# A change to a kernel

A Trainium2 kernel in raw Bass. Each change is traced through the code before it is run; then its result is given, and at the end why.

## The inputs

From the reference program:

~~~python
D_MODEL = 1024
BATCH = 1
SEQ = 256
DEPTH = 1
D_MIX = D_MODEL
MOBA_HEADS = 8
MOBA_HEAD_DIM = 64
MOBA_WIDTH = MOBA_HEADS * MOBA_HEAD_DIM
MOBA_BLOCK = 256
MOBA_TOPK = 3
MOBA_QCHUNK = 128
ROPE_THETA = 500000.0
ROPE_DIM = MOBA_HEAD_DIM // 4
DN_HEADS = 4
DN_KEY_DIM = 128
DN_VAL_DIM = 128
DN_QK_WIDTH = DN_HEADS * DN_KEY_DIM
DN_WIDTH = DN_HEADS * DN_VAL_DIM
DN_CONV = 4
DN_CONV_CH = 2 * DN_QK_WIDTH + DN_WIDTH
DN_CHUNK = 64
IN_SPLITS = (MOBA_WIDTH, MOBA_WIDTH, MOBA_WIDTH, MOBA_WIDTH,
             DN_QK_WIDTH, DN_QK_WIDTH, DN_WIDTH, DN_WIDTH, DN_HEADS, DN_HEADS)
D_IN = sum(IN_SPLITS)
NORM_EPS = 1e-6
NEG_INF = -1e30
kernel_name = "hymba_moba_gated_deltanet_layer"
_drawn_inputs = setup_inputs
def setup_inputs(seed: int = 0) -> dict:
    key = jax.random.key(seed)
    ks = jax.random.split(key, 12)
    f32 = jnp.float32
    nrm = lambda k_, shape: jax.random.normal(k_, shape, f32)
    x = nrm(ks[0], (BATCH, SEQ, D_MODEL))
    c = nrm(ks[1], (BATCH, D_MODEL))
    ada_w = nrm(ks[2], (DEPTH, D_MODEL, 3 * D_MODEL)) * (0.5 * D_MODEL ** -0.5)
    ada_b = 0.01 * nrm(ks[3], (DEPTH, 3 * D_MODEL))
    pre_norm_w = 1.0 + 0.02 * nrm(ks[4], (DEPTH, D_MODEL))
    post_norm_w = 1.0 + 0.02 * nrm(ks[5], (DEPTH, D_MODEL))
    w_in = nrm(ks[6], (DEPTH, D_MODEL, D_IN)) * D_MODEL ** -0.5
    conv_w = nrm(ks[7], (DEPTH, DN_CONV, DN_CONV_CH)) * DN_CONV ** -0.5
    a_log = jnp.log(jax.random.uniform(ks[8], (DEPTH, DN_HEADS), f32, 1.0, 16.0))
    dt = jnp.exp(jax.random.uniform(ks[9], (DEPTH, DN_HEADS), f32, math.log(0.001), math.log(0.1)))
    dt_bias = dt + jnp.log(-jnp.expm1(-dt))
    dn_norm_w = 1.0 + 0.02 * nrm(ks[10], (DEPTH, DN_VAL_DIM))
    w_out = nrm(ks[11], (DEPTH, D_MIX, D_MODEL)) * D_MIX ** -0.5
    return {"x": x, "c": c, "ada_w": ada_w, "ada_b": ada_b, "pre_norm_w": pre_norm_w,
            "post_norm_w": post_norm_w, "w_in": w_in, "conv_w": conv_w, "a_log": a_log,
            "dt_bias": dt_bias, "dn_norm_w": dn_norm_w, "w_out": w_out}
def setup_inputs(seed=0):
    import zlib
    import numpy as np
    out = dict(_drawn_inputs(seed))
    spreads = {}
    factors = {'ada_b': 4.716, 'pre_norm_w': 6.122, 'post_norm_w': 22.603, 'dn_norm_w': 27.97}
    for name, (base, spread) in spreads.items():
        noise = np.random.default_rng([zlib.crc32(name.encode()), seed]).standard_normal(out[name].shape)
        drawn = base * np.exp(spread * noise) if base else spread * noise
        out[name] = __import__('jax').numpy.asarray(drawn.astype(out[name].dtype))
    for name, factor in factors.items():
        out[name] = (out[name] * factor).astype(out[name].dtype)
    return out
~~~

## The kernel

This version passes the check below. Parts that the changes do not touch are left out, as marked.

~~~python
from contextlib import ExitStack
import numpy as np
import concourse.bass as bass
from concourse import mybir
F32 = mybir.dt.float32
F32R = mybir.dt.float32r
ACT = mybir.ActivationFunctionType
ALU = mybir.AluOpType
AX = mybir.AxisListType
P = 128
D = 1024
S = 256
NT = S // P
NK = D // P
AH, AD = 8, 64
AW = AH * AD
DH, DK = 4, 128
# ... lines 18 to 21 left out
NTH = NT * DH
MQ, MK, MV, MG = 0, AW, 2 * AW, 3 * AW
DQ, DZ, DBA = 4 * AW, 4 * AW + 3 * DW, 4 * AW + 4 * DW
NQKV = 3 * DW // P
# ... lines 26 to 33 stand in the diff
N1 = 2 * NK
N2 = 20
N3 = NK
HQ = 3 * DW // 2
GROUPS = [MQ, MK, MG, MV, MQ + 256, MK + 256, MV + 256, MG + 256, DZ, DZ + 256]
def build(nc, x, c, ada_w, ada_b, pre_w, post_w, w_in, conv_w, a_log, dt_bias, dnw, w_out, const, out):
    with ExitStack() as ctx:
        def sb(name, shape, dt=F32, into=ctx):
            return into.enter_context(nc.sbuf_tensor(name, shape, dt))
        def sem(name):
            return ctx.enter_context(nc.semaphore(name))
        bank = [ctx.enter_context(nc.psum_tensor(f"bank{b}", [P, 512], F32)) for b in range(8)]
        cst = sb("cst", [P, NCONST])
        ident = cst[:, C_ID:C_ID + P]
# ... lines 48 to 51 left out
        epsc = sb("epsc", [P, 2])
        sml = sb("sml", [P, 64])
# ... lines 54 to 62 left out
        stat = sb("stat", [P, 96])
        wba = sb("wba", [P, NK, 8])
        hhi = sb("hhi", [P, NK, S], F32R)
        hlo = sb("hlo", [P, NK, S], F32R)
# ... lines 67 to 93 left out
        with ExitStack() as e:
            xs = sb("xs", [P, NT, D], into=e)
# ... lines 96 to 98 left out
            hT = sb("hT", [P, NK, S], into=e)
            cv = sb("cv", [P, NQKV, S], into=e)
        def th_array(name):
            return sb(name, [P, NTH, P])
        kw, kd, vb = th_array("kw"), th_array("kd"), th_array("vb")
# ... lines 104 to 124 stand in the diff
        hi_done, lo_done, unit_done, group_ready = map(sem, ("hi_done", "lo_done", "unit_done", "group_ready"))
        qkv_ready, tap_done, conv_done, ctanh_done, silu_done, sq_done = map(
            sem, ("qkv_ready", "tap_done", "conv_done", "ctanh_done", "silu_done", "sq_done"))
        ba_ready, ba_abs, ba_ln, g_done, cum_ready, cum_copied, ssq_ready, lsq_done, cols_done, ecol_done = map(
            sem, ("ba_ready", "ba_abs", "ba_ln", "g_done", "cum_ready", "cum_copied", "ssq_ready", "lsq_done", "cols_done",
                  "ecol_done"))
# ... lines 131 to 140 stand in the diff
            sem, ("shuffled", "times_sin", "rope_done", "v_copied", "gtanh_done", "gate_done"))
# ... lines 142 to 149 stand in the diff
            return buf[:, n % SPL, 0:(HQ if n < N1 else UNIT)]
        def four(b):
            return bank[b][:, :].rearrange("p (h j) -> p h j", h=4)
        def two(b):
# ... lines 154 to 161 stand in the diff
        GQK = {0: (qT, 0), 1: (kT, 0), 4: (qT, 2), 5: (kT, 2)}
        GV = {3: 0, 6: 1}
        GG = {2: (gm, 0), 7: (gm, 2), 8: (gz, 0), 9: (gz, 2)}
# ... lines 165 to 180 left out
        def _(sp):
            for r0, n, src in ((R_C, 8, c.rearrange("a (r p) -> (a r) p", p=P)),
                               (R_SHIFT, 16, ada_b[:, 0:2 * D].rearrange("a (r p) -> (a r) p", p=P)),
                               (R_PRE, 8, pre_w.rearrange("a (r p) -> (a r) p", p=P)),
# ... lines 185 to 193 stand in the diff
                for hf in range(2):
                    for part in range(2):
                        src = ada_w[0, 4 * hf * P:(4 * hf + 4) * P, part * D + q * 256:part * D + (q + 1) * 256]
                        sp.dma_start(ada[q % 2][:, 4 * hf:4 * hf + 4, part * 256:(part + 1) * 256],
                                     src.rearrange("(k p) n -> p k n", p=P)).then_inc(ada_loaded[q % 2][hf], 16)
            def load_unit(n):
                if n >= RAW:
                    sp.wait_ge(lo_done, n - RAW + 1)
# ... lines 202 to 211 left out
                sp.dma_start(dst, src).then_inc(raw_loaded[n % RAW], 16)
            def load_gate(i):
                if i == 0:
                    sp.wait_ge(acc_done, 3)
                else:
                    sp.wait_ge(gate_acc, NK)
                for hf in range(2):
                    src = ada_w[0, 4 * hf * P:(4 * hf + 4) * P, 2 * D + i * 512:2 * D + (i + 1) * 512]
# ... lines 220 to 225 stand in the diff
            load_ada(2)
# ... lines 227 to 238 stand in the diff
                load_unit(n)
            load_gate(0)
            for n in range(N1 + 8, N1 + 15):
# ... lines 242 to 247 left out
            sp.wait_ge(gate_acc, 2 * NK)
            sp.dma_start(outb[:, 0, :], post_w[0].partition_broadcast(P)).then_inc(postw_loaded, 16)
            sp.dma_start(xres[:, :, :], x[0].rearrange("(t p) n -> p t n", p=P)).then_inc(xres_loaded, 16)
            for n in range(N1 + N2 + 3, N1 + N2 + N3):
                load_unit(n)
            for t in range(NT):
                for hf in range(2):
                    sp.wait_ge(y_done, 2 * t + hf + 1)
                    sp.dma_start(out[0, t * P:(t + 1) * P, hf * 512:(hf + 1) * 512],
                                 outb[:, t, hf * 512:(hf + 1) * 512]).then_inc(stored, 16)
            sp.wait_ge(stored, 16 * 2 * NT)
        @block.gpsimd
        def _(pool):
            pool.memset(accg[:, :], 0.0).then_inc(pool_init, 1)
# ... lines 262 to 293 stand in the diff
            def link(ins):
                steps[0] += 1
                ins.then_inc(act_step, 1)
                act.wait_ge(act_step, steps[0])
            def hi(n):
# ... lines 299 to 301 left out
                act.activation(split_u(whi, n), raw_u(n), ACT.Copy).then_inc(hi_done, 1)
            act.wait_ge(pcol_done, 1)
            act.activation(sml[:, 0:8], pcol[:, R_C:R_C + 8], ACT.Tanh, scale=0.5).then_inc(c_tanh, 1)
            for t in range(NT):
                act.wait_ge(x_loaded[t], 16)
# ... lines 307 to 314 stand in the diff
                act.wait_ge(xT_ready, b + 1)
                act.activation(xT[:, 2 * b:2 * b + 2, :], two(b), ACT.Copy).then_inc(xT_done, 1)
            def h_hi(q):
                act.wait_ge(h_done, q + 1)
                act.activation(hhi[:, 2 * q:2 * q + 2, :], hT[:, 2 * q:2 * q + 2, :], ACT.Copy).then_inc(hhi_done, 1)
# ... lines 320 to 329 left out
            def taps(m):
                act.wait_ge(qkv_ready, m + 1)
                for i in (PAIRS[m], PAIRS[m] + 1):
                    act.activation(cv[:, i, :], bank[i // 2][:, (i % 2) * S:(i % 2 + 1) * S], ACT.Copy,
                                   scale=convh[:, 3 * NQKV + i:3 * NQKV + i + 1]).then_inc(tap_done, 1)
# ... lines 335 to 344 left out
            def softplus():
                act.wait_ge(ba_abs, 1)
                link(act.activation(zz[:, 2:4, :], zz[:, 4:6, :], ACT.Exp, scale=-1.0))
                act.activation(zz[:, 4:6, :], zz[:, 2:4, :], ACT.Ln, bias=1.0).then_inc(ba_ln, 1)
                act.wait_ge(dab_loaded, 32)
                act.activation(dab[:, 4:8], dab[:, 4:8], ACT.Exp).then_inc(expa_done, 1)
            def norms():
                act.wait_ge(ssq_ready, 1)
                act.activation(lsq[:, 0, :], bank[6][:, 0:NTH], ACT.Ln, bias=epsc[:, 0:1]).then_inc(lsq_done, 1)
                act.activation(lsq[:, 1, :], bank[6][:, NTH:2 * NTH], ACT.Ln, bias=epsc[:, 1:2], scale=float(DK)).then_inc(lsq_done, 1)
            def factors():
                act.wait_ge(cols_done, 1)
                act.activation(ecol[:, :, :], cols[:, 0:3, :], ACT.Exp).then_inc(ecol_done, 1)
                act.activation(glx[:, :], gcs[:, 2 * NTH:], ACT.Exp).then_inc(ecol_done, 1)
            def decays(t):
                act.wait_ge(rows_ready, t + 1)
                act.activation(heads(qd, t), four(5), ACT.Exp).then_inc(rows_exp, 1)
# ... lines 362 to 373 stand in the diff
                act.activation(vt[:, :, i * 256:(i + 1) * 256], two(bank_of_group(u)), ACT.Copy).then_inc(v_copied, 1)
            def gate_tanh(i):
# ... lines 376 to 380 left out
                act.activation(th[:, i % 2, :], bank[bank_of_group(u)][:, :], ACT.Tanh, scale=0.5).then_inc(gtanh_done, 1)
            def probs(m):
# ... lines 383 to 385 left out
                for e in range(2):
                    for qt in range(NT):
                        i, o, w = 2 * (2 * m + e) + qt, qt * P, (qt + 1) * P
                        act.activation(pr[:, e, o:o + w], bank[ATT[e]][:, o:o + w], ACT.Exp, scale=AD ** -0.5,
                                       bias=stat[:, 16 + i:17 + i], accum_out=stat[:, 32 + i:33 + i]).then_inc(p_done, 1)
            def pT_copy(m):
# ... lines 392 to 394 left out
                for e in range(2):
                    act.activation(pT[:, e, :], bank[ATT[e]][:, 0:384], ACT.Copy).then_inc(pT_copied, 1)
            def heads_hi(m):
                act.wait_ge(oa_done, m + 1)
                act.activation(ohi[:, m, :], stg[:, m % 2, 0:S], ACT.Copy).then_inc(oa_hi, 1)
            def wT_copy(t):
                act.wait_ge(wT_ready, t + 1)
                act.activation(heads(wT, t), four(2 + 2 * t), ACT.Copy, scale=-1.0).then_inc(wT_copied, 1)
            def vnew_copy(n):
                act.wait_ge(vnew_ready, n + 1)
                r = slice((n % 2) * CHUNK, (n % 2 + 1) * CHUNK)
                act.activation(heads(vnew, n // 2)[r], four(2)[r], ACT.Copy).then_inc(vnew_copied, 1)
            def o_norm(t):
                act.wait_ge(o_ready, t + 1)
# ... lines 409 to 417 stand in the diff
            def y_norm(t):
                act.wait_ge(y_ready, t + 1)
                for hf in range(2):
                    if t >= 1 and hf == 0:
                        act.wait_ge(ysq_done, 2 * t)
# ... lines 423 to 430 stand in the diff
            softplus()
            conv_tanh(0)
# ... lines 433 to 459 left out
            pT_copy(0)
            v_copy(0)
# ... lines 462 to 491 stand in the diff
            hi(N1 + N2 + 1)
            wT_copy(0)
            wT_copy(1)
            hi(N1 + N2 + 2)
# ... lines 496 to 511 left out
        def _(dve):
            steps = [0]
            def link(ins):
                steps[0] += 1
                ins.then_inc(dve_step, 1)
                dve.wait_ge(dve_step, steps[0])
            dve.memset(ones[:, :], 1.0)
            dve.memset(epsc[:, 0:1], EPS)
            dve.memset(epsc[:, 1:2], DK * EPS).then_inc(dve_init, 1)
            dve.wait_ge(prow_turned, 1)
            dve.tensor_copy(pcol[:, :], bank[7][:, 0:NROWS]).then_inc(pcol_done, 1)
            dve.wait_ge(pcol_done, 1)
            dve.tensor_scalar(convh[:, :], pcol[:, R_CONV:], 0.5, None, ALU.mult)
            dve.tensor_scalar(dnwh[:, :], pcol[:, R_DNW:R_DNW + 1], 0.5, None, ALU.mult)
            dve.wait_ge(c_tanh, 1)
# ... lines 527 to 532 stand in the diff
                    dve.wait_ge(mod_ready, q - 1)
                for k in range(NK):
                    if k % 4 == 0:
                        dve.wait_ge(ada_loaded[q % 2][k // 4], 32 * (q // 2 + 1))
                    if k == 0:
                        ins = dve.tensor_scalar(a, ada[q % 2][:, k, :], sml[:, 24 + k:25 + k], None, ALU.mult)
                    else:
                        ins = dve.scalar_tensor_tensor(a, ada[q % 2][:, k, :], sml[:, 24 + k:25 + k], a, ALU.mult, ALU.add)
                    if k < NK - 1:
                        link(ins)
                    else:
                        ins.then_inc(acc_done, 1)
            def modulate(q):
                k2, b = slice(2 * q, 2 * q + 2), bank[6 + q % 2]
                dve.wait_ge(mod_ready, q + 1)
                dve.tensor_tensor(mod_b[:, k2], b[:, 0:2], pcol[:, R_SHIFT + 2 * q:R_SHIFT + 2 * q + 2], ALU.add)
                link(dve.tensor_tensor(sml[:, 32:34], b[:, 2:4], pcol[:, R_SCALE + 2 * q:R_SCALE + 2 * q + 2], ALU.add))
                dve.scalar_tensor_tensor(mod_a[:, k2], sml[:, 32:34], 1.0, pcol[:, R_PRE + 2 * q:R_PRE + 2 * q + 2],
                                         ALU.add, ALU.mult).then_inc(mod_read, 1)
                dve.wait_ge(mod_read, q + 1)
                dve.wait_ge(xT_done, q + 1)
# ... lines 554 to 564 stand in the diff
                    dve.wait_ge(tap_done, 2 * m + 2)
                    for j in range(1, 4):
                        w = convh[:, (3 - j) * NQKV + i:(3 - j) * NQKV + i + 1]
                        ins = dve.scalar_tensor_tensor(cv[:, i, j:], b[:, 0:S - j], w, cv[:, i, j:], ALU.mult, ALU.add)
# ... lines 569 to 571 left out
            def conv_silu(m):
                i = PAIRS[m]
                dve.wait_ge(ctanh_done, m + 1)
                dve.scalar_tensor_tensor(qkvs[:, i:i + 2, :], th[:, m % 2, :].rearrange("p (a s) -> p a s", a=2), 1.0, cv[:, i:i + 2, :],
                                         ALU.add, ALU.mult).then_inc(silu_done, 1)
            def gates_in():
                ba = bank[6][:, 0:16].rearrange("p (t n) -> p t n", t=NT)
                z = [zz[:, a, :].rearrange("p (t h) -> p t h", t=NT) for a in range(2)]
                dve.wait_ge(ba_ready, 1)
                dve.wait_ge(dab_loaded, 32)
                dve.tensor_scalar(z[0], ba[:, :, 0:4], -1.0, None, ALU.mult)
                link(dve.tensor_tensor(z[1], ba[:, :, 4:8], dab[:, 0:4].unsqueeze(1).to_broadcast([P, NT, DH]), ALU.add))
                dve.scalar_tensor_tensor(zz[:, 4:6, :], zz[:, 0:2, :], -1.0, zz[:, 0:2, :], ALU.mult, ALU.max).then_inc(ba_abs, 1)
# ... lines 585 to 604 left out
            def k_tokens(t):
# ... lines 606 to 608 left out
                dve.tensor_tensor(heads(kd, t), four(2 + t), over_cols(ecol[:, 1, t * DH:(t + 1) * DH]), ALU.mult).then_inc(ktok_used, 1)
            def v_tokens(t):
                dve.wait_ge(vtok_ready, t + 1)
                dve.tensor_tensor(heads(vb, t), four(4 + t), over_cols(ecol[:, 2, t * DH:(t + 1) * DH]), ALU.mult).then_inc(vtok_used, 1)
# ... lines 613 to 623 left out
            def decayed(t):
                dve.wait_ge(kk_ready, t + 1)
                dve.wait_ge(dec_done, 2 * t + 2)
                dve.tensor_tensor(heads(am, t), four(2), heads(dec[:, 0, :, :], t), ALU.mult).then_inc(a_done, 1)
# ... lines 628 to 648 stand in the diff
                dve.stream_shuffle(rot[:, 0, :], bank[bank_of_group(u)][:, :], [p ^ 8 if p < 16 else p for p in range(32)]).then_inc(shuffled, 1)
                link(dve.tensor_tensor(rot[:, 2, :].rearrange("p (a s) -> p a s", a=2), two(bank_of_group(u)),
                                       cst[:, C_COS:C_COS + S].unsqueeze(1).to_broadcast([P, 2, S]), ALU.mult))
# ... lines 652 to 654 left out
            def gate(i):
# ... lines 656 to 658 left out
                dve.scalar_tensor_tensor(dst[:, j:j + 2, :], th[:, i % 2, :].rearrange("p (a s) -> p a s", a=2), 1.0, two(bank_of_group(u)),
                                         ALU.add, ALU.mult).then_inc(gate_done, 1)
            def maxima(m):
# ... lines 662 to 669 left out
                dve.tensor_scalar(stat[:, 16 + 4 * m:20 + 4 * m], stat[:, 4 * m:4 * m + 4], -(AD ** -0.5), None, ALU.mult).then_inc(nmax_done, 1)
# ... lines 671 to 684 left out
            def heads_lo(m):
                dve.wait_ge(oa_hi, m + 1)
                dve.tensor_tensor(olo[:, m, :], stg[:, m % 2, 0:S], ohi[:, m, :].bitcast(F32), ALU.subtract).then_inc(oa_split, 1)
            def gate_sums(i, k0, k1):
# ... lines 689 to 691 left out
                for k in range(k0, k1):
                    if k % 4 == 0:
                        dve.wait_ge(ada_loaded[0][k // 4], 64 + 16 * (i + 1))
                    if k > 0:
                        dve.wait_ge(gate_acc, NK * i + k)
                    dve.scalar_tensor_tensor(a, ada0[:, k, :], sml[:, 24 + k:25 + k], a, ALU.mult, ALU.add).then_inc(gate_acc, 1)
            def gate_rows(i):
                dve.wait_ge(gate_ready, i + 1)
                dve.wait_ge(postw_loaded, 16)
                dve.tensor_tensor(accg[:, i * 512:(i + 1) * 512], bank[6][:, :], outb[:, 0, i * 512:(i + 1) * 512], ALU.mult).then_inc(gp_done, 1)
            def state_update(n):
                dve.wait_ge(state_ready, n + 1)
                for h in range(DH):
                    ins = dve.scalar_tensor_tensor(state[:, h, :], state[:, h, :], glx[:, n * DH + h:n * DH + h + 1], four(3)[:, h, :],
                                                   ALU.mult, ALU.add)
                ins.then_inc(state_done, 1)
            def o_sums(t):
# ... lines 709 to 715 stand in the diff
            def o_gate(t):
                dve.wait_ge(oT_ready, t + 1)
                dve.wait_ge(oa_split, 4)
                dve.scalar_tensor_tensor(stg[:, t, :].rearrange("p (h s) -> p h s", h=4), four(4 + t), dnwh[:, :], gz[:, :, t * P:(t + 1) * P],
                                         ALU.mult, ALU.mult).then_inc(odn_done, 1)
            def dn_lo(t):
                dve.wait_ge(odn_hi, t + 1)
                dve.tensor_tensor(olo[:, 4:8, t * P:(t + 1) * P], stg[:, t, :].rearrange("p (h s) -> p h s", h=4),
                                  ohi[:, 4:8, t * P:(t + 1) * P].bitcast(F32), ALU.subtract).then_inc(odn_split, 1)
# ... lines 725 to 731 stand in the diff
                    o = outb[:, t, hf * 512:(hf + 1) * 512]
# ... lines 733 to 738 stand in the diff
            conv(1)
            cum_copy()
# ... lines 741 to 761 left out
            decayed(1)
            v_tokens(0)
# ... lines 764 to 795 stand in the diff
            gate_rows(1)
            state_update(0)
# ... lines 798 to 810 left out
        def _(pe):
            def three(out, a, b, ia, ib, start, stop, skip=False):
                pe.matmul(out, a[0][ia], b[0][ib], start=start, stop=False, skip_group_check=skip)
                pe.matmul(out, a[1][ia], b[0][ib], start=False, stop=False, skip_group_check=skip)
# ... lines 815 to 821 stand in the diff
                for k in (2 * b, 2 * b + 1):
                    for t in range(NT):
                        ins = pe.transpose(bank[b][:, (k % 2) * S + t * P:(k % 2) * S + (t + 1) * P], xn[:, t, k * P:(k + 1) * P], ident)
                ins.then_inc(xT_ready, 1)
            def mod(q):
                pe.wait_ge(acc_done, q + 1)
                if q == 1:
                    pe.wait_ge(pcol_done, 1)
# ... lines 830 to 839 left out
            def qkv_products(k):
                pe.wait_ge(hlo_done, k // 2 + 1)
                if k == 0:
                    pe.wait_ge(xT_done, 4)
# ... lines 844 to 861 left out
            def half(j):
                u, n = j // 2, N1 + j
                b = bank_of_group(u)
                if j % 2 == 0:
# ... lines 866 to 869 left out
                    elif u - 2 in GQK:
                        pe.wait_ge(rope_done, ROPES.index(u - 2) + 1)
                    elif u - 2 in GV:
                        pe.wait_ge(v_copied, VS.index(u - 2) + 1)
                    else:
                        pe.wait_ge(gate_done, GATES.index(u - 2) + 1)
                pe.wait_ge(lo_done, n + 1)
                for kk in range(4):
                    k = 4 * (j % 2) + kk
                    for i in range(2):
# ... lines 880 to 885 left out
                        else:
                            ins = three(out, w_parts, h_parts, (slice(None), n % SPL, slice(kk * 256 + i * P, kk * 256 + (i + 1) * P)),
                                        (slice(None), k, slice(None)), start=(k == 0 and i == 0), stop=(k == NK - 1), skip=True)
                        if last and j % 2 == 0:
                            ins.then_inc(unit_done, 1)
                        if last and j % 2 == 1:
# ... lines 892 to 897 stand in the diff
                    pe.matmul(bank[6][:, t * DH:(t + 1) * DH], cst[:, C_TRI:C_TRI + P], gt, start=True, stop=True)
                    pe.matmul(bank[6][:, NTH + t * DH:NTH + (t + 1) * DH], cst[:, C_CHK:C_CHK + P], gt, start=True, stop=True)
                    for r in range(2):
                        o = 2 * NTH + (2 * t + r) * DH
# ... lines 902 to 937 left out
            def kk_products(t):
                if t == 0:
                    pe.wait_ge(ktok_used, 2)
                else:
                    pe.wait_ge(a_done, 2)
                for b, o in ((2, 4), (3, 0)):
                    for h in range(DH):
                        ins = pe.matmul(four(b)[:, h, :], qkvs[:, 4 + h, t * P:(t + 1) * P], qkvs[:, o + h, t * P:(t + 1) * P],
                                        start=True, stop=True)
# ... lines 947 to 980 stand in the diff
                    ins.then_inc(wT_ready, 1)
            def vnew_products(n):
                t, r = n // 2, slice((n % 2) * CHUNK, (n % 2 + 1) * CHUNK)
                pe.wait_ge(wT_copied, NT)
                pe.wait_ge(state_done, n + 1)
                if n >= 1:
                    pe.wait_ge(vnew_copied, n)
# ... lines 988 to 991 left out
                ins.then_inc(vnew_ready, 1)
# ... lines 993 to 996 left out
            def state_products(n):
                t, r = n // 2, slice((n % 2) * CHUNK, (n % 2 + 1) * CHUNK)
                pe.wait_ge(vnew_copied, n + 1)
# ... lines 1000 to 1102 left out
            pv(0)
            half(9)
            z_products(0)
# ... lines 1106 to 1134 stand in the diff
            x_products(5)
            gate_sum(1)
# ... lines 1137 to 1161 left out
def constants():
# ... lines 1163 to 1178 left out
    c[:, C_CHK:C_CHK + P] = same
    c[:, C_MA:C_MA + P] = np.where(same & (i > j), 1e30, -1e30)
    c[:, C_MQ:C_MQ + P] = np.where(same & (i <= j), 1e30, -1e30)
# ... lines 1182 to 1188 stand in the diff
    import concourse.bacc as bacc
    from concourse.bass_utils import run_bass_kernel_spmd
    nc = bacc.Bacc("TRN2", target_bir_lowering=False, num_devices=1)
# ... lines 1192 to 1201 left out
~~~

## The check

Each version is built for the chip and then run in the instruction-level simulator with its race detector on. The run must end, and the outputs must be finite and agree with the reference within bounds. A version can fail by a data race, a semaphore race, a deadlock, NaN or inf, wrong values, a read of memory that it has not written, or a refusal by the build. The simulator fills memory that was never written with NaN and refuses most reads of bytes that still belong to an earlier tile. The race detector takes semaphore waits and drains, with what follows from them, as order. Queue order serves between TensorE's matmuls and transposes, except in the row-tile case below; on another engine it does not order a compute instruction's write after an earlier compute instruction's read, whatever the distance. It also counts as data races, when nothing orders them, two engines on one PSUM bank and 32-partition quadrant, reads included; two matmuls from different row tiles of one tiling mode into one bank and quadrant; and two Pool instructions in which different Q7 cores both read or both write the same 16 partitions, the cores being counted from each operand's start partition. A wait on an engine's compute instruction covers its earlier compute instructions. Most reads of SBUF or PSUM bytes last written under another tensor's name are refused, padding included.

## Change 1, to the kernel above

~~~diff
--- before.py
+++ after.py
@@ -26,8 +26,9 @@
 R_C, R_SHIFT, R_SCALE, R_PRE, R_DNW, R_CONV = 0, 8, 16, 24, 32, 33
 NROWS = R_CONV + 4 * NQKV
 LEVELS = 6
-C_COS, C_SIN, C_ID, C_TRI, C_CHK, C_MA, C_MQ, C_CM, C_LV = 0, 256, 512, 640, 768, 896, 1024, 1152, 1408
-NCONST = C_LV + LEVELS * P
+HALF = P // 2
+C_ID, C_COS, C_SIN, C_TRI, C_CHK, C_MA, C_MQ, C_CM, C_LV = 0, 128, 384, 640, 768, 896, 1024, 1152, 1408
+NCONST = C_LV + LEVELS * HALF
 UNIT = 1024
 RAW = 5
 SPL = 4
@@ -104,21 +105,22 @@
         dec = sb("dec", [P, 2, NTH, P])
         am, qkd, qd = th_array("am"), th_array("qkd"), th_array("qd")
         ti, tt = th_array("ti"), th_array("tt")
-        zt, ml = th_array("zt"), th_array("ml")
-        wT, vnew = zt, kw
+        zt = sb("zt", [P, NTH, HALF])
+        wT, vnew = am, kw
         state = sb("state", [P, DH, P])
         on = sb("on", [P, DH, P])
         ada = [ada0, ada1]
         sq = dec[:, :, :, :].rearrange("p a b c -> p (a b c)").rearrange("p (i s) -> p i s", s=S)
-        prow_loaded, const_loaded, level_loaded, dab_loaded, wba_loaded = map(
-            sem, ("prow_loaded", "const_loaded", "level_loaded", "dab_loaded", "wba_loaded"))
+        prow_loaded, ident_loaded, const_loaded, dab_loaded, wba_loaded = map(
+            sem, ("prow_loaded", "ident_loaded", "const_loaded", "dab_loaded", "wba_loaded"))
         gbias_loaded, postw_loaded, xres_loaded, stored = map(sem, ("gbias_loaded", "postw_loaded", "xres_loaded", "stored"))
         x_loaded = [sem(f"x_loaded{t}") for t in range(NT)]
         ada_loaded = [[sem(f"ada_loaded{s}{h}") for h in range(2)] for s in range(2)]
         raw_loaded = [sem(f"raw_loaded{s}") for s in range(RAW)]
         dve_step, act_step = sem("dve_step"), sem("act_step")
-        pool_init, dve_init, prow_turned, pcol_done, c_tanh, sc_done, xms_done, xn_done, xT_ready, xT_done, expa_done = map(
-            sem, ("pool_init", "dve_init", "prow_turned", "pcol_done", "c_tanh", "sc_done", "xms_done", "xn_done", "xT_ready",
+        pool_init, tt_init, dve_init, prow_turned, pcol_done, c_tanh, sc_done, xms_done, xstd_done, xrstd_done, xn_done, xT_ready, xT_done, expa_done = map(
+            sem, ("pool_init", "tt_init", "dve_init", "prow_turned", "pcol_done", "c_tanh", "sc_done", "xms_done", "xstd_done",
+                  "xrstd_done", "xn_done", "xT_ready",
                   "xT_done", "expa_done"))
         acc_done, mod_ready, mod_read, h_done, hhi_done, hlo_done = map(
             sem, ("acc_done", "mod_ready", "mod_read", "h_done", "hhi_done", "hlo_done"))
@@ -131,10 +133,10 @@
         rows_ready, rows_exp, row_sums, dec_done, kk_ready, a_done, ktok_ready, ktok_used, vtok_ready, vtok_used, qd_done = map(
             sem, ("rows_ready", "rows_exp", "row_sums", "dec_done", "kk_ready", "a_done", "ktok_ready", "ktok_used",
                   "vtok_ready", "vtok_used", "qd_done"))
-        ml_done, z_ready, z_copied, x_ready, t_done, wT_ready, wT_copied = map(
-            sem, ("ml_done", "z_ready", "z_copied", "x_ready", "t_done", "wT_ready", "wT_copied"))
-        vnew_ready, vnew_copied, state_ready, state_done, o_ready, osq_done, oss_done, orstd_done, on_done = map(
-            sem, ("vnew_ready", "vnew_copied", "state_ready", "state_done", "o_ready", "osq_done", "oss_done", "orstd_done",
+        z_ready, z_masked, turned, ti_done, x_ready, t_done, wT_ready, wT_copied = map(
+            sem, ("z_ready", "z_masked", "turned", "ti_done", "x_ready", "t_done", "wT_ready", "wT_copied"))
+        vnew_ready, vnew_copied, state_ready, state_done, o_ready, osq_done, oss_done, ostd_done, on_done = map(
+            sem, ("vnew_ready", "vnew_copied", "state_ready", "state_done", "o_ready", "osq_done", "oss_done", "ostd_done",
                   "on_done"))
         oT_ready, odn_done, odn_hi, odn_split = map(sem, ("oT_ready", "odn_done", "odn_hi", "odn_split"))
         shuffled, times_sin, rope_done, v_copied, gtanh_done, gate_done = map(
@@ -142,8 +144,8 @@
         s_ready, nmax_done, p_done, pn_done, pT_ready, pT_copied, pv_ready, oa_done, oa_hi, oa_split = map(
             sem, ("s_ready", "nmax_done", "p_done", "pn_done", "pT_ready", "pT_copied", "pv_ready", "oa_done", "oa_hi",
                   "oa_split"))
-        gate_acc, gate_ready, gp_done, y_ready, ysq_done, ysum_done, yrstd_done, y_done = map(
-            sem, ("gate_acc", "gate_ready", "gp_done", "y_ready", "ysq_done", "ysum_done", "yrstd_done", "y_done"))
+        gate_acc, gate_ready, gp_done, y_ready, ysq_done, ysum_done, ystd_done, y_done = map(
+            sem, ("gate_acc", "gate_ready", "gp_done", "y_ready", "ysq_done", "ysum_done", "ystd_done", "y_done"))
         def raw_u(n):
             return raw[:, n % RAW, 0:(HQ if n < N1 else UNIT)]
         def split_u(buf, n):
@@ -154,8 +156,12 @@
             return bank[b][:, :].rearrange("p (a s) -> p a s", a=2)
         def heads(a, t):
             return a[:, t * DH:(t + 1) * DH, :]
-        def over_heads(col):
-            return cst[:, col:col + P].unsqueeze(1).to_broadcast([P, DH, P])
+        def odd(ap, l):
+            return ap.rearrange("p (n two b) -> p n two b", two=2, b=1 << l)[:, :, 1, :]
+        def heads_odd(a, t, l):
+            return heads(a, t).rearrange("p h (n two b) -> p (h n) two b", two=2, b=1 << l)[:, :, 1, :]
+        def halves(b, o):
+            return bank[b][:, o:o + DH * HALF].rearrange("p (h j) -> p h j", h=DH)
         def over_cols(ap):
             return ap.unsqueeze(2).to_broadcast([P, DH, P])
         BULK, ATT, YB = [7, 0], [1, 6], [[7, 0], [1, 6]]
@@ -185,9 +191,7 @@
                                (R_DNW, 1, dnw),
                                (R_CONV, 4 * NQKV, conv_w.rearrange("a j (i p) -> (a j i) p", p=P))):
                 sp.dma_start(prow[r0:r0 + n, :], src).then_inc(prow_loaded, 16)
-            sp.dma_start(cst[:, 0:C_LV], const[:, 0:C_LV]).then_inc(const_loaded, 16)
-            for t in range(NT):
-                sp.dma_start(xs[:, t, :], x[0, t * P:(t + 1) * P, :]).then_inc(x_loaded[t], 16)
+            sp.dma_start(ident, const[:, C_ID:C_ID + P]).then_inc(ident_loaded, 16)
             def load_ada(q):
                 if q >= 2:
                     sp.wait_ge(acc_done, q - 1)
@@ -220,6 +224,8 @@
                     sp.dma_start(ada0[:, 4 * hf:4 * hf + 4, :],
                                  src.rearrange("(k p) n -> p k n", p=P)).then_inc(ada_loaded[0][hf], 16)
             load_ada(0)
+            for t in range(NT):
+                sp.dma_start(xs[:, t, :], x[0, t * P:(t + 1) * P, :]).then_inc(x_loaded[t], 16)
             load_ada(1)
             for n in range(0, 4):
                 load_unit(n)
@@ -227,12 +233,12 @@
             for n in range(4, 8):
                 load_unit(n)
             load_ada(3)
+            sp.dma_start(cst[:, C_COS:], const[:, C_COS:]).then_inc(const_loaded, 16)
             sp.dma_start(dab[:, 0:4], dt_bias[0].partition_broadcast(P)).then_inc(dab_loaded, 16)
             sp.dma_start(dab[:, 4:8], a_log[0].partition_broadcast(P)).then_inc(dab_loaded, 16)
             sp.dma_start(wba[:, :, :], w_in[0, :, DBA:DBA + 8].rearrange("(k p) n -> p k n", p=P)).then_inc(wba_loaded, 16)
             for n in range(8, N1 + 2):
                 load_unit(n)
-            sp.dma_start(cst[:, C_LV:], const[:, C_LV:]).then_inc(level_loaded, 16)
             sp.wait_ge(pool_init, 1)
             sp.dma_start(accg[0:1, :], ada_b[:, 2 * D:3 * D]).then_inc(gbias_loaded, 16)
             for n in range(N1 + 2, N1 + 8):
@@ -262,32 +268,73 @@
             def lo(n):
                 pool.wait_ge(hi_done, n + 1)
                 pool.tensor_tensor(split_u(wlo, n), raw_u(n), split_u(whi, n).bitcast(F32), ALU.subtract).then_inc(lo_done, 1)
-            def level_mask(l):
-                for t in range(NT):
-                    if l == 0:
-                        pool.wait_ge(level_loaded, 16)
-                        pool.wait_ge(a_done, 2 * t + 1)
-                    else:
-                        pool.wait_ge(z_ready, NT * (l - 1) + t + 1)
-                        if l == 1:
-                            pool.wait_ge(t_done, 2 * t + 2)
-                    pool.tensor_tensor(heads(ml, t), heads(am, t), over_heads(C_LV + l * P), ALU.mult).then_inc(ml_done, 1)
+            def h_lo(q):
+                pool.wait_ge(hhi_done, q + 1)
+                k2 = slice(2 * q, 2 * q + 2)
+                pool.tensor_tensor(hlo[:, k2, :], hT[:, k2, :], hhi[:, k2, :].bitcast(F32), ALU.subtract).then_inc(hlo_done, 1)
+            def start_inverse():
+                pool.wait_ge(ident_loaded, 16)
+                pool.tensor_copy(tt[:, :, :], ident.unsqueeze(1).to_broadcast([P, NTH, P])).then_inc(tt_init, 1)
             def rope_sin(r):
+                pool.wait_ge(const_loaded, 16)
                 pool.wait_ge(shuffled, r + 1)
                 if r >= 1:
                     pool.wait_ge(rope_done, r)
                 pool.tensor_tensor(rot[:, 1, :].rearrange("p (a s) -> p a s", a=2), rot[:, 0, :].rearrange("p (a s) -> p a s", a=2),
                                    cst[:, C_SIN:C_SIN + S].unsqueeze(1).to_broadcast([P, 2, S]), ALU.mult).then_inc(times_sin, 1)
-            for n in range(N1 + 3):
-                lo(n)
-            for j in range(N2):
-                if j in (1, 3, 9, 12):
-                    rope_sin((1, 3, 9, 12).index(j))
-                if j in (8, 9, 11, 13, 15, 17):
-                    level_mask((8, 9, 11, 13, 15, 17).index(j))
-                lo(N1 + 3 + j)
-            for n in range(N1 + N2 + 3, N1 + N2 + N3):
-                lo(n)
+            start_inverse()
+            h_lo(0)
+            h_lo(1)
+            lo(0)
+            lo(1)
+            lo(2)
+            lo(3)
+            h_lo(2)
+            lo(4)
+            lo(5)
+            lo(6)
+            lo(7)
+            h_lo(3)
+            lo(8)
+            lo(9)
+            lo(10)
+            lo(11)
+            lo(12)
+            lo(13)
+            lo(14)
+            lo(15)
+            lo(N1 + 0)
+            lo(N1 + 1)
+            lo(N1 + 2)
+            lo(N1 + 3)
+            rope_sin(0)
+            lo(N1 + 4)
+            lo(N1 + 5)
+            rope_sin(1)
+            lo(N1 + 6)
+            lo(N1 + 7)
+            lo(N1 + 8)
+            lo(N1 + 9)
+            lo(N1 + 10)
+            lo(N1 + 11)
+            rope_sin(2)
+            lo(N1 + 12)
+            lo(N1 + 13)
+            lo(N1 + 14)
+            rope_sin(3)
+            lo(N1 + 15)
+            lo(N1 + 16)
+            lo(N1 + 17)
+            lo(N1 + 18)
+            lo(N1 + 19)
+            lo(N1 + N2 + 0)
+            lo(N1 + N2 + 1)
+            lo(N1 + N2 + 2)
+            lo(N1 + N2 + 3)
+            lo(N1 + N2 + 4)
+            lo(N1 + N2 + 5)
+            lo(N1 + N2 + 6)
+            lo(N1 + N2 + 7)
         @block.scalar
         def _(act):
             steps = [0]
@@ -307,8 +354,8 @@
                 act.activation(xn[:, t, :], xs[:, t, :], ACT.Square, accum_out=sml[:, 16 + t:17 + t]).then_inc(xms_done, 1)
             act.wait_ge(xms_done, 2)
             act.wait_ge(dve_init, 1)
-            link(act.activation(sml[:, 18:20], sml[:, 16:18], ACT.Ln, scale=1.0 / D, bias=epsc[:, 0:1]))
-            link(act.activation(sml[:, 20:22], sml[:, 18:20], ACT.Exp, scale=-0.5))
+            act.activation(sml[:, 18:20], sml[:, 16:18], ACT.Sqrt, scale=1.0 / D, bias=epsc[:, 0:1]).then_inc(xstd_done, 1)
+            act.wait_ge(xrstd_done, 1)
             for t in range(NT):
                 act.activation(xn[:, t, :], xs[:, t, :], ACT.Copy, scale=sml[:, 20 + t:21 + t]).then_inc(xn_done, 1)
             for b in range(4):
@@ -362,12 +409,10 @@
                 for a in range(2):
                     act.wait_ge(row_sums, 2 * t + a + 1)
                     act.activation(heads(dec[:, a, :, :], t), heads(dec[:, a, :, :], t), ACT.Exp).then_inc(dec_done, 1)
-            def z_copy(l):
+            def ti_copy(l):
                 for t in range(NT):
-                    act.wait_ge(z_ready, NT * l + t + 1)
-                    if l >= 2:
-                        act.wait_ge(x_ready, NT * (l - 2) + t + 1)
-                    act.activation(heads(zt, t), four(2 + 2 * t), ACT.Copy).then_inc(z_copied, 1)
+                    act.wait_ge(turned, NT * (l - 1) + t + 1)
+                    act.activation(heads(ti, t), four(3 + 2 * t), ACT.Copy).then_inc(ti_done, 1)
             def v_copy(i):
                 u = VS[i]
                 act.wait_ge(group_ready, u + 1)
@@ -409,9 +454,8 @@
                 act.wait_ge(gate_done, 4)
                 act.activation(th[:, t, :], bank[4 + t][:, :], ACT.Square).then_inc(osq_done, 1)
                 act.wait_ge(oss_done, t + 1)
-                link(act.activation(stat[:, 56 + 4 * t:60 + 4 * t], stat[:, 48 + 4 * t:52 + 4 * t], ACT.Ln, scale=1.0 / DK,
-                                    bias=epsc[:, 0:1]))
-                act.activation(stat[:, 64 + 4 * t:68 + 4 * t], stat[:, 56 + 4 * t:60 + 4 * t], ACT.Exp, scale=-0.5).then_inc(orstd_done, 1)
+                act.activation(stat[:, 56 + 4 * t:60 + 4 * t], stat[:, 48 + 4 * t:52 + 4 * t], ACT.Sqrt, scale=1.0 / DK,
+                               bias=epsc[:, 0:1]).then_inc(ostd_done, 1)
             def dn_hi(t):
                 act.wait_ge(odn_done, t + 1)
                 act.activation(ohi[:, 4:8, t * P:(t + 1) * P], stg[:, t, :].rearrange("p (h s) -> p h s", h=4), ACT.Copy).then_inc(odn_hi, 1)
@@ -423,8 +467,7 @@
                     act.activation(th[:, hf, :], bank[YB[t][hf]][:, :], ACT.Square,
                                    accum_out=sml[:, 40 + 2 * t + hf:41 + 2 * t + hf]).then_inc(ysq_done, 1)
                 act.wait_ge(ysum_done, t + 1)
-                link(act.activation(sml[:, 46 + t:47 + t], sml[:, 44 + t:45 + t], ACT.Ln, scale=1.0 / D, bias=epsc[:, 0:1]))
-                act.activation(sml[:, 48 + t:49 + t], sml[:, 46 + t:47 + t], ACT.Exp, scale=-0.5).then_inc(yrstd_done, 1)
+                act.activation(sml[:, 46 + t:47 + t], sml[:, 44 + t:45 + t], ACT.Sqrt, scale=1.0 / D, bias=epsc[:, 0:1]).then_inc(ystd_done, 1)
             taps(0)
             taps(1)
             hi(N1 + 1)
@@ -462,30 +505,30 @@
             hi(N1 + 10)
             hi(N1 + 11)
             heads_hi(0)
-            z_copy(1)
+            ti_copy(1)
             probs(1)
             hi(N1 + 12)
             hi(N1 + 13)
             pT_copy(1)
-            z_copy(2)
+            ti_copy(2)
             heads_hi(1)
             hi(N1 + 14)
             probs(2)
             hi(N1 + 15)
             v_copy(1)
             pT_copy(2)
-            z_copy(3)
+            ti_copy(3)
             hi(N1 + 16)
             gate_tanh(1)
             hi(N1 + 17)
             heads_hi(2)
-            z_copy(4)
+            ti_copy(4)
             probs(3)
             hi(N1 + 18)
             gate_tanh(2)
             pT_copy(3)
             hi(N1 + 19)
-            z_copy(5)
+            ti_copy(5)
             heads_hi(3)
             hi(N1 + N2)
             gate_tanh(3)
@@ -527,6 +570,9 @@
             link(dve.scalar_tensor_tensor(sml[:, 8:16], sml[:, 0:8], 1.0, pcol[:, R_C:R_C + 8], ALU.add, ALU.mult))
             dve.tensor_scalar(sml[:, 24:32], sml[:, 8:16], 0.5, None, ALU.mult).then_inc(sc_done, 1)
             dve.wait_ge(sc_done, 1)
+            def x_rstd():
+                dve.wait_ge(xstd_done, 1)
+                dve.reciprocal(sml[:, 20:22], sml[:, 18:20]).then_inc(xrstd_done, 1)
             def mod_sums(q):
                 a = acc[:, q % 2, :]
                 if q >= 2:
@@ -554,11 +600,6 @@
                 for k in (2 * q, 2 * q + 1):
                     ins = dve.tensor_scalar(hT[:, k, :], xT[:, k, :], mod_a[:, k:k + 1], mod_b[:, k:k + 1], ALU.mult, ALU.add)
                 ins.then_inc(h_done, 1)
-                dve.wait_ge(hhi_done, q + 1)
-                dve.tensor_tensor(hlo[:, k2, :], hT[:, k2, :], hhi[:, k2, :].bitcast(F32), ALU.subtract).then_inc(hlo_done, 1)
-            for q in range(4):
-                mod_sums(q)
-                modulate(q)
             def conv(m):
                 for i in (PAIRS[m], PAIRS[m] + 1):
                     b = bank[i // 2][:, (i % 2) * S:(i % 2 + 1) * S]
@@ -628,21 +669,26 @@
                 dve.tensor_tensor(heads(qkd, t), four(3), heads(dec[:, 1, :, :], t), ALU.mult).then_inc(a_done, 1)
                 dve.wait_ge(rows_exp, t + 1)
                 dve.tensor_tensor(heads(qd, t), heads(qd, t), qkvs[:, 0:4, t * P:(t + 1) * P], ALU.mult).then_inc(qd_done, 1)
-            def first_inverse():
+            def mask_z(l):
                 for t in range(NT):
-                    dve.wait_ge(z_ready, t + 1)
-                    dve.tensor_tensor(heads(tt, t), over_heads(C_ID), four(2 + 2 * t), ALU.subtract).then_inc(t_done, 1)
-                    dve.wait_ge(ml_done, t + 1)
-                    dve.tensor_tensor(heads(ti, t), over_heads(C_ID), heads(ml, t), ALU.subtract).then_inc(t_done, 1)
+                    dve.wait_ge(z_ready, NT * l + t + 1)
+                    ins = dve.tensor_tensor(heads(zt, t), halves(2 + 2 * t, 0),
+                                            cst[:, C_LV + l * HALF:C_LV + (l + 1) * HALF].unsqueeze(1).to_broadcast([P, DH, HALF]), ALU.mult)
+                    ins.then_inc(z_masked, 1)
+                    if l == 0:
+                        dve.wait_ge(z_masked, t + 1)
+                        dve.wait_ge(tt_init, 1)
+                        dve.tensor_tensor(heads_odd(tt, t, 0), heads_odd(tt, t, 0),
+                                          heads(zt, t).rearrange("p h (n b) -> p (h n) b", b=1), ALU.subtract).then_inc(t_done, 1)
             def merge(l):
                 for t in range(NT):
                     dve.wait_ge(x_ready, NT * (l - 1) + t + 1)
-                    if l < LEVELS - 1:
-                        dve.tensor_tensor(heads(ti, t), heads(ti, t), four(3 + 2 * t), ALU.subtract)
-                    dve.tensor_tensor(heads(tt, t), heads(tt, t), four(2 + 2 * t), ALU.subtract).then_inc(t_done, 1)
+                    x_t = halves(2 + 2 * t, DH * HALF).rearrange("p h (n b) -> p (h n) b", b=1 << l)
+                    dve.tensor_tensor(heads_odd(tt, t, l), heads_odd(tt, t, l), x_t, ALU.subtract).then_inc(t_done, 1)
             def rope(r):
                 u = ROPES[r]
                 dst, i = GQK[u]
+                dve.wait_ge(const_loaded, 16)
                 dve.wait_ge(group_ready, u + 1)
                 if r >= 1:
                     dve.wait_ge(times_sin, r)
@@ -709,7 +755,8 @@
                 dve.wait_ge(osq_done, t + 1)
                 dve.tensor_reduce(stat[:, 48 + 4 * t:52 + 4 * t], th[:, t, :].rearrange("p (h j) -> p h j", h=4), AX.X, ALU.add).then_inc(oss_done, 1)
             def o_scale(t):
-                dve.wait_ge(orstd_done, t + 1)
+                dve.wait_ge(ostd_done, t + 1)
+                link(dve.reciprocal(stat[:, 64 + 4 * t:68 + 4 * t], stat[:, 56 + 4 * t:60 + 4 * t]))
                 if t >= 1:
                     dve.wait_ge(oT_ready, t)
                 dve.tensor_tensor(on[:, :, :], four(4 + t), over_cols(stat[:, 64 + 4 * t:68 + 4 * t]), ALU.mult).then_inc(on_done, 1)
@@ -725,7 +772,8 @@
             def finish(t):
                 dve.wait_ge(ysq_done, 2 * t + 2)
                 dve.tensor_tensor(sml[:, 44 + t:45 + t], sml[:, 40 + 2 * t:41 + 2 * t], sml[:, 41 + 2 * t:42 + 2 * t], ALU.add).then_inc(ysum_done, 1)
-                dve.wait_ge(yrstd_done, t + 1)
+                dve.wait_ge(ystd_done, t + 1)
+                link(dve.reciprocal(sml[:, 48 + t:49 + t], sml[:, 46 + t:47 + t]))
                 dve.wait_ge(gp_done, 2)
                 dve.wait_ge(xres_loaded, 16)
                 for hf in range(2):
@@ -733,6 +781,15 @@
                     link(dve.scalar_tensor_tensor(o, bank[YB[t][hf]][:, :], sml[:, 48 + t:49 + t], accg[:, hf * 512:(hf + 1) * 512],
                                                   ALU.mult, ALU.mult))
                     dve.tensor_tensor(o, o, xres[:, t, hf * 512:(hf + 1) * 512], ALU.add).then_inc(y_done, 1)
+            mod_sums(0)
+            x_rstd()
+            modulate(0)
+            mod_sums(1)
+            modulate(1)
+            mod_sums(2)
+            modulate(2)
+            mod_sums(3)
+            modulate(3)
             gates_in()
             conv(0)
             gates_out()
@@ -764,32 +821,37 @@
             v_tokens(1)
             gate_sums(0, 0, 4)
             gated_heads(0)
-            first_inverse()
+            mask_z(0)
             maxima(1)
             rope(2)
             normalise(1)
             heads_lo(0)
             gate_sums(0, 4, 8)
+            mask_z(1)
             merge(1)
             gated_heads(1)
             rope(3)
             maxima(2)
             heads_lo(1)
             normalise(2)
+            mask_z(2)
             merge(2)
             gate_sums(1, 0, 4)
             gate(1)
             gated_heads(2)
+            mask_z(3)
             merge(3)
             heads_lo(2)
             maxima(3)
             gate_sums(1, 4, 8)
             normalise(3)
+            mask_z(4)
             merge(4)
             gate(2)
             gated_heads(3)
             heads_lo(3)
             gate_rows(0)
+            mask_z(5)
             merge(5)
             dve.memset(state[:, :, :], 0.0).then_inc(state_done, 1)
             gate(3)
@@ -815,7 +877,7 @@
                 return pe.matmul(out, a[0][ia], b[1][ib], start=False, stop=stop, skip_group_check=skip)
             w_parts, h_parts, o_parts = (whi, wlo), (hhi, hlo), (ohi, olo)
             pe.wait_ge(prow_loaded, 16 * 5)
-            pe.wait_ge(const_loaded, 16)
+            pe.wait_ge(ident_loaded, 16)
             pe.transpose(bank[7][:, 0:NROWS], prow[0:NROWS, :], ident[0:NROWS, 0:NROWS]).then_inc(prow_turned, 1)
             pe.wait_ge(xn_done, NT)
             for b in range(4):
@@ -892,6 +954,7 @@
                             ins.then_inc(group_ready, 1)
             def cum():
                 g = zz[:, 0, :]
+                pe.wait_ge(const_loaded, 16)
                 pe.wait_ge(g_done, 1)
                 for t in range(NT):
                     gt = g[:, t * DH:(t + 1) * DH]
@@ -947,34 +1010,36 @@
                 ins.then_inc(kk_ready, 1)
             def z_products(l):
                 for t in range(NT):
-                    pe.wait_ge(ml_done, NT * l + t + 1)
                     if l == 0:
                         pe.wait_ge(a_done, 4)
                         if t == 1:
                             pe.wait_ge(vtok_used, 1)
                     else:
-                        pe.wait_ge(t_done, 2 * NT + NT * (l - 2) + t + 1 if l >= 2 else 2 * t + 2)
+                        pe.wait_ge(t_done, NT * (l - 1) + t + 1)
                     for h in range(DH):
                         i = t * DH + h
-                        if l == 0:
-                            ins = pe.transpose(four(2 + 2 * t)[:, h, :], ml[:, i, :], ident)
-                        else:
-                            ins = pe.matmul(four(2 + 2 * t)[:, h, :], ml[:, i, :], tt[:, i, :], start=True, stop=True)
+                        ins = pe.matmul(halves(2 + 2 * t, 0)[:, h, :], am[:, i, :], odd(tt[:, i, :] if l >= 1 else ident, l),
+                                        start=True, stop=True)
                     ins.then_inc(z_ready, 1)
-            def x_products(l):
+            def t_turn(l):
                 for t in range(NT):
-                    pe.wait_ge(z_copied, NT * (l - 1) + t + 1)
+                    pe.wait_ge(t_done, NT * (l - 1) + t + 1)
                     if l == 1 and t == 1:
                         pe.wait_ge(vtok_used, 2)
                     for h in range(DH):
+                        ins = pe.transpose(four(3 + 2 * t)[:, h, :], tt[:, t * DH + h, :], ident)
+                    ins.then_inc(turned, 1)
+            def x_products(l):
+                for t in range(NT):
+                    pe.wait_ge(z_masked, NT * l + t + 1)
+                    pe.wait_ge(ti_done, NT * (l - 1) + t + 1)
+                    for h in range(DH):
                         i = t * DH + h
-                        if l < LEVELS - 1:
-                            pe.matmul(four(3 + 2 * t)[:, h, :], zt[:, i, :], ti[:, i, :], start=True, stop=True)
-                        ins = pe.matmul(four(2 + 2 * t)[:, h, :], ti[:, i, :], zt[:, i, :], start=True, stop=True)
+                        ins = pe.matmul(halves(2 + 2 * t, DH * HALF)[:, h, :], ti[:, i, :], zt[:, i, :], start=True, stop=True)
                     ins.then_inc(x_ready, 1)
             def w_products():
                 for t in range(NT):
-                    pe.wait_ge(t_done, 2 * NT + NT * (LEVELS - 2) + t + 1)
+                    pe.wait_ge(t_done, NT * (LEVELS - 1) + t + 1)
                     for h in range(DH):
                         i = t * DH + h
                         ins = pe.matmul(four(2 + 2 * t)[:, h, :], kw[:, i, :], tt[:, i, :], start=True, stop=True)
@@ -1106,29 +1171,34 @@
             scores(1)
             half(10)
             z_products(1)
+            t_turn(1)
             p_turn(1)
             half(11)
             x_products(1)
             pv(1)
             half(12)
             z_products(2)
+            t_turn(2)
             scores(2)
             half(13)
             x_products(2)
             p_turn(2)
             half(14)
             z_products(3)
+            t_turn(3)
             pv(2)
             half(15)
             x_products(3)
             half(16)
             z_products(4)
+            t_turn(4)
             scores(3)
             half(17)
             x_products(4)
             p_turn(3)
             half(18)
             z_products(5)
+            t_turn(5)
             pv(3)
             gate_sum(0)
             half(19)
@@ -1182,7 +1252,9 @@
     c[:, C_CM + P:C_CM + 2 * P] = np.where(j <= i, 0.0, -1e30)
     for l in range(LEVELS):
         b = 1 << l
-        c[:, C_LV + l * P:C_LV + (l + 1) * P] = (i // (2 * b) == j // (2 * b)) & (i // b % 2 == 1) & (j // b % 2 == 0)
+        q = np.arange(HALF)[None, :]
+        q = q // b * 2 * b + b + q % b
+        c[:, C_LV + l * HALF:C_LV + (l + 1) * HALF] = (i // (2 * b) == q // (2 * b)) & (i // b % 2 == 0)
     return c
 _INS = ["x", "c", "ada_w", "ada_b", "pre_norm_w", "post_norm_w", "w_in", "conv_w", "a_log", "dt_bias", "dn_norm_w", "w_out"]
 def kernel(**inputs):
~~~

### Trace

1. Hunks in order.
- Constants: `C_ID` moves to 0, `C_COS` to 128, `C_SIN` to 384; the level masks shrink to 64 columns each, so NCONST = 1408 + 384 = 1792.
- Buffers: `zt` becomes [P, 8, 64], `ml` goes, `wT` becomes `am`.
- Semaphores: `ident_loaded`, `tt_init`, `xstd_done`, `xrstd_done`, `z_masked`, `turned`, `ti_done`, `ostd_done` and `ystd_done` arrive; the `ml`, `z_copied`, `level_loaded`, `orstd_done` and `yrstd_done` ones go.
- Views: `odd`, `heads_odd`, `halves`.
- SP: the identity alone first, x after `load_ada(0)`, the remaining constants after `load_ada(3)`.
- Pool: `h_lo` and `start_inverse` are added, `level_mask` removed, the order unrolled.
- ACT: Sqrt replaces Ln/Exp; `ti_copy` replaces `z_copy`.
- DVE: reciprocals, `mask_z`, a new `merge`.
- PE: half-width Z and X in banks 2 and 4, `t_turn` in banks 3 and 5.
- `constants()`: new masks.

2. Constants. SP loads `cst[:, 0:128]` and later `cst[:, 128:]`; together they cover all 1792 columns. PE waits `ident_loaded` before its first transpose and `const_loaded` in `cum`. `rope` and `rope_sin` wait `const_loaded`. `mask_z(0)` reads `C_LV` with no wait of its own, but it waits `z_ready`, and PE issues `z_products(0)` after the constant wait in `cum`. The mask bytes are ordered by that chain.

3. Does the half-width algebra hold? `tt` holds T transposed. Z = am^T times the odd-block columns of `tt`. Column q of T^T has rows only in q's own b-block, so masking afterwards to even block rows of the same 2b block equals masking `am` first. At l=0 T is I, so `tt[odd] -= Z`. X = `ti`^T Z has columns only in odd blocks, so updating those columns is complete. For b=32, `heads_odd` has 4·2=8 groups of 32 and `x_t` also 8 groups of 32. For b=1 both have 256 groups of 1. Values close.

4. Counts. `t_done` is 2 after `mask_z(0)` and gains 2 for each merge. `z_products(1)`, t=0, waits 1; `z_products(5)`, t=1, waits 2·4+2=10, which is `merge(4)`; `w_products`, t=1, waits 12. `z_masked` for level 5, t=1, is 12. `ti_done` and `turned` for level 5 reach 10. All match their producers.

5. Banks 2 and 4. PE writes columns 0-255 for level l after `merge(l-1)` has read columns 256-511 of the same bank, by the `t_done` wait. X is written after `z_masked`, so the DVE read of Z has ended. Bank 3: `t_turn(l+1)` follows `t_done` of level l, hence `x_ready`, hence `ti_done`. Bank 5 at l=1 waits `vtok_used` 2. No collision in these lines.

6. SBUF reuse in the inverse. `mask_z(l)` overwrites `zt` after `z_ready` of level l, and PE completes the earlier `x_products` before that. `merge(l)` writes `tt` after `x_ready`, which follows `t_turn(l)` and `z_products(l)`. ACT writes `ti` after `turned`, later in PE order than the preceding X products. `wT = am` is written after `wT_ready`, later than the last PE read of `am`. Ordered.

7. Pool order. SP's `load_unit(7)` needs `lo_done` 3, and `load_ada(3)` stands behind it. Pool issues lo(0) to lo(3) before `h_lo(2)`, so `load_ada(3)` can follow; `h_lo(3)` comes after. The ACT order for `hi` and `h_hi` is left out. No printed cycle appears.

8. New early write: `start_inverse` runs `pool.wait_ge(ident_loaded, 16)` and then `pool.tensor_copy(tt[:, :, :], ...)`. Before the change `tt` was first written in `first_inverse`, long after the front end. Who else owns these bytes at the start? `xs`, `hT` and `cv` are entered into the inner `ExitStack() as e`, which closes before `th_array` is used. Leaving the context frees their space, and `kw` onward reuse it from the same base.

9. Offsets in KiB per partition: `kw` 0-4, `kd` 4-8, `vb` 8-12, `dec` 12-20, `am` 20-24, `qkd` 24-28, `qd` 28-32, `ti` 32-36, `tt` 36-40. In the inner scope `xs` is 0-8, then come three left-out lines, then `hT` (8) and `cv` (12). The printed three sum to 28, so any 12 KiB in the omitted lines puts 36-40 inside the scope. `xn` is [P, 2, 1024], 8 KiB, and `xT` is [P, 8, 256], 8 KiB; neither declaration is printed, and both serve only the front end. `ada1` (16 KiB) is likewise used only by the modulation, while `ada0` lives on for the gate. If those three are the omitted lines, they take 8-40 and `tt` covers the last 4 KiB of them.

10. Is any such overlap ordered? Suppose it is `ada1`: `load_ada(1)` waits on nothing from Pool. Suppose `xn` or `xT`: ACT waits `x_loaded` or `xT_ready`, neither of which follows a Pool write. Suppose `hT`: DVE's `modulate(0)` waits `mod_ready` and `xT_done`, again without Pool. `tt_init` is awaited only in `mask_z(0)`. So the Pool copy and those writes are unordered. Only for `cv` does an order exist, through `hlo_done`; there the identity would be overwritten, and the later read of `tt` would meet bytes last written under `cv`.

11. Other additions. The reciprocals wait `xstd_done`, `ostd_done` and `ystd_done`, and the dependent reads are fenced by `link` or `xrstd_done`. Sqrt is an ordinary table function; its budget is loose, but the Trainium skill's ScalarE page gives a measured 58 ULP maximum on [1,2). The `odd` moving operand is a plain three-dimensional free pattern in SBUF.

12. Weighing. The inverse's algebra, counts and bank use close. The riskiest access is the early `tt` initialisation into space shared with front-end buffers; its only wait is `ident_loaded`. The omitted declarations keep the exact partner unseen, but most layouts make it an unordered write against a front-end buffer, and the `cv` layout gives a refused read instead. A data race is the leading forecast; a pass needs an inner scope of at most 36 KiB.

Verdict before the run: it fails with a data race (chance of passing: 33 in 100).

### Result

The version read memory that it had not written, or went out of bounds.

~~~text
RuntimeError: Attempt to read data for sbuf tensor tt (id: 62) accessed memory that's potentially conflicting with
  - hT (line 43, 
~~~

## Trying a fix

Steps 8 to 10 found this: `tt` (id: 62) shares bytes with `hT`, whose later writes leave the early identity copy refused when read. The message is cut after `hT (line 43, `, so further owners may follow. The copy must follow all front-end use; `a_done` 4 supplies that.

~~~diff
--- before.py
+++ after.py
@@ -275,4 +275,5 @@
             def start_inverse():
                 pool.wait_ge(ident_loaded, 16)
+                pool.wait_ge(a_done, 4)
                 pool.tensor_copy(tt[:, :, :], ident.unsqueeze(1).to_broadcast([P, NTH, P])).then_inc(tt_init, 1)
             def rope_sin(r):
@@ -283,5 +284,4 @@
                 pool.tensor_tensor(rot[:, 1, :].rearrange("p (a s) -> p a s", a=2), rot[:, 0, :].rearrange("p (a s) -> p a s", a=2),
                                    cst[:, C_SIN:C_SIN + S].unsqueeze(1).to_broadcast([P, 2, S]), ALU.mult).then_inc(times_sin, 1)
-            start_inverse()
             h_lo(0)
             h_lo(1)
@@ -317,4 +317,5 @@
             lo(N1 + 9)
             lo(N1 + 10)
+            start_inverse()
             lo(N1 + 11)
             rope_sin(2)
~~~

`a_done` 4 follows every `modulate`, `h_lo` and convolution through the DVE and PE chains, so `tt` then owns its bytes, whether the neighbour was `hT` or `cv`. The new place lies before `rope_sin(2)`, which needs DVE past `mask_z(0)`, and is where the removed `level_mask(0)` waited for `a_done` 3, so a deadlock is unlikely. The remaining risk is a second fault in the half-width inverse that the refused read hid. Chance of passing: 85 in 100.

The patched version passed the check.

The run confirms that the late copy closes the refused read; the patched version was not run on a chip. That `a_done` 4 follows every convolution rests partly on left-out DVE lines. The patch cures the fault but gives up the copy's overlap with the front end; a wait on `hlo_done` 4 would cover the printed uses of `hT`, but left-out PE lines may read `hT` as well, so whether that wait would be enough is open. "Steps 8 to 10 found this" overstates: step 10 kept the refused read for `cv`.

## Why change 1 failed

The check states the rule: most reads of bytes last written under another tensor's name are refused. The likely refused read is `heads_odd(tt, t, 0)` in `mask_z(0)`; its `tt_init` wait counts the copy but cannot show that the bytes survived. Before the change `first_inverse` wrote `tt` in full, late. A chip would be harmed (not run): the inverse would start partly from modulated activations where it needs the identity.

The trace in hindsight. Step 8 found the place, but steps 10 and 12 ranked it wrongly. Step 10 said "Only for `cv` does an order exist", and so kept the refused read for `cv`. DVE runs every `modulate` before `mask_z(0)`, while the Pool copy needs only the identity load. An overlap with `hT` ends in the same refused read where the writes of `hT` are ordered after the copy.

The order claim is false for part of `hT`: `mod_sums(3)` needs `load_ada(3)`, which stands behind `load_unit(7)` and its wait for `lo_done` 3, after the copy in Pool's order. So `modulate(3)` is ordered after it; the earlier calls show no such line.

Step 9's guess of 32 KiB for `xn`, `xT` and `ada1` would put `hT` at 40 to 48, clear of `tt` at 36 to 40; by that count the left-out lines likely take more than 20 and less than 32 KiB.

Step 11 miscounts the `odd` operand: it has a partition dimension and two free dimensions, not three free ones. That does not bear on the failure.

The race named for the earlier `hT` writes is not in the message; the `a_done` wait of the patched version orders those too.

To carry over. When an initialising write moves ahead of a front end whose buffers were freed into the same space, check that every read and write of those bytes by the former owners comes before it; a semaphore proving the initialisation ran does not prove its bytes are still there at the read.
